# A change to a kernel

A Trainium2 kernel in raw Bass. Each change is traced through the code before it is run; then its result is given, and at the end why.

## The inputs

From the reference program:

~~~python
D_MODEL = 1024
BATCH = 1
SEQ = 1024
DEPTH = 1
GRID_W = 64
CONV_W = 512
CONV_K = 3
N_HEADS = 8
HEAD_DIM = 64
ATTN_W = N_HEADS * HEAD_DIM
WIN_R = 8
WIN_C = 16
Q_ROWS = 8
Q_COLS = 16
K_COLS = 32
N_CBLK = GRID_W // Q_COLS
NEG_INF = -1e30
N_BRANCH = 2
PROJ_W = 3 * CONV_W + 3 * ATTN_W + N_BRANCH * D_MODEL
N_EXPERTS = 32
TOP_K = 4
D_EXPERT = D_MODEL
SWIGLU_ALPHA = 1.702
SWIGLU_LIMIT = 7.0
MOE_BLOCK = 128
NORM_EPS = 1e-6
kernel_name = "hybrid_shortconv_natten_moe_block"
_drawn_inputs = setup_inputs
def setup_inputs(seed: int = 0) -> dict:
    key = jax.random.key(seed)
    ks = jax.random.split(key, 20)
    f32 = jnp.float32
    nrm = lambda k, shape, scale: jax.random.normal(k, shape, f32) * scale
    L, D, E, F = DEPTH, D_MODEL, N_EXPERTS, D_EXPERT
    return {
        'x': nrm(ks[0], (BATCH, SEQ, D), 1.0),
        'norm_mix': 1.0 + nrm(ks[1], (L, D), 0.01),
        'w_in': nrm(ks[2], (L, D, PROJ_W), D ** -0.5),
        'conv_w': nrm(ks[3], (L, CONV_K, CONV_W), CONV_K ** -0.5),
        'w_out_conv': nrm(ks[4], (L, CONV_W, D), CONV_W ** -0.5),
        'q_norm': 1.0 + nrm(ks[5], (L, HEAD_DIM), 0.01),
        'k_norm': 1.0 + nrm(ks[6], (L, HEAD_DIM), 0.01),
        'rpb': nrm(ks[7], (L, N_HEADS, 2 * WIN_R - 1, 2 * WIN_C - 1), 0.02),
        'w_out_attn': nrm(ks[8], (L, ATTN_W, D), ATTN_W ** -0.5),
        'w_o': nrm(ks[9], (L, D, D), D ** -0.5),
        'norm_ffn': 1.0 + nrm(ks[10], (L, D), 0.01),
        'w_router': nrm(ks[11], (L, D, E), D ** -0.5),
        'b_router': nrm(ks[12], (L, E), 0.01),
        'w_gate': nrm(ks[13], (L, E, D, F), D ** -0.5),
        'b_gate': nrm(ks[14], (L, E, F), 0.01),
        'w_up': nrm(ks[15], (L, E, D, F), D ** -0.5),
        'b_up': nrm(ks[16], (L, E, F), 0.01),
        'w_down': nrm(ks[17], (L, E, F, D), F ** -0.5),
        'b_down': nrm(ks[18], (L, E, D), 0.01),
    }
def setup_inputs(seed=0):
    import zlib
    import numpy as np
    out = dict(_drawn_inputs(seed))
    spreads = {}
    factors = {'q_norm': 7.264,
     'k_norm': 8.0,
     'rpb': 17.458,
     'b_gate': 8.0,
     'b_up': 21.606,
     'b_down': 8.0}
    for name, (base, spread) in spreads.items():
        noise = np.random.default_rng([zlib.crc32(name.encode()), seed]).standard_normal(out[name].shape)
        drawn = base * np.exp(spread * noise) if base else spread * noise
        out[name] = __import__('jax').numpy.asarray(drawn.astype(out[name].dtype))
    for name, factor in factors.items():
        out[name] = (out[name] * factor).astype(out[name].dtype)
    return out
~~~

## The kernel

This version passes the check below. Parts that the changes do not touch are left out, as marked.

~~~python
from contextlib import ExitStack
import numpy as np
import concourse.bass as bass
from concourse import mybir
F32 = mybir.dt.float32
F32R = mybir.dt.float32r
BF16 = mybir.dt.bfloat16
I32 = mybir.dt.int32
U32 = mybir.dt.uint32
ALU = mybir.AluOpType
ACT = mybir.ActivationFunctionType
AX = mybir.AxisListType
P = 128
D = 1024
S = 1024
KT = D // P
TT = S // P
CONV = 512
HEADS, HD = 8, 64
GRID_W, ROWS = 64, S // 64
WIN_R, WIN_C = 8, 16
QR, QC = 8, 16
# ... lines 23 to 28 left out
E, TOPK = 32, 4
SLOTS = 160
PICKS = 2 * P
# ... lines 32 to 46 left out
MSLOT = 4
WIN = 15 * 63 + 48
def layout(np_inputs):
    a = {k: np.asarray(v) for k, v in np_inputs.items()}
    cols = lambda v: np.ascontiguousarray(v.reshape(-1, P).T)
# ... lines 52 to 57 left out
    return {
        "x": a["x"][0], "nmix": cols(a["norm_mix"][0]), "w_in": a["w_in"][0],
# ... lines 60 to 63 left out
        "nffn": a["norm_ffn"], "nffnc": cols(a["norm_ffn"][0]), "w_r": a["w_router"][0], "b_r": a["b_router"],
# ... lines 65 to 83 left out
def build(nc, A, out):
    ctx = ExitStack()
    with ctx:
        def sem(name):
            return ctx.enter_context(nc.semaphore(name))
        def sb(name, shape, dt=F32, where=ctx):
            return where.enter_context(nc.sbuf_tensor(name, shape, dt))
        psum = ctx.enter_context(nc.psum_tensor("psum", [P, 8 * 512], F32))
        bank = [psum[:, 512 * i:512 * i + 512] for i in range(8)]
        h2_rows = nc.dram_tensor("h2_rows", [ROWS_OUT, D], F32).ap()
# ... lines 94 to 103 stand in the diff
        zero_bf = sb("zero_bf", [P, 2], BF16)
        br_b = sb("br_b", [P, E])
        nffnc = sb("nffnc", [P, KT])
        wr = sb("wr", [P, KT, E])
# ... lines 108 to 125 left out
        rows_bf = sb("rows_bf", [P, TT, E, 6], BF16)
# ... lines 127 to 138 left out
        ra, rb_ = ring[:, MSLOT, :], ring[:, MSLOT + 1, :]
# ... lines 140 to 207 left out
        moe = ExitStack()
        xg = sb("xg", [P, D], where=moe)
        xgb = sb("xgb", [P, QD], where=moe)
        aT_hi = sb("aT_hi", [P, KT, P], F32R, where=moe)
        aT_lo = sb("aT_lo", [P, KT, P], F32R, where=moe)
        aTb = sb("aTb", [P, 2, P], where=moe)
        xTb = sb("xTb", [P, 2, P], where=moe)
        gtb = sb("gtb", [P, QD], where=moe)
        gt = sb("gt", [P, D], where=moe)
        ut = sb("ut", [P, D], where=moe)
        st = sb("st", [P, D], where=moe)
        xT_hi = sb("xT_hi", [P, KT, P], F32R, where=moe)
        xT_lo = sb("xT_lo", [P, KT, P], F32R, where=moe)
        utb = sb("utb", [P, QD], where=moe)
        stb = sb("stb", [P, QD], where=moe)
        ys = sb("ys", [P, D], where=moe)
        ysb = sb("ysb", [P, QD], where=moe)
        brow_gu = sb("brow_gu", [P, 2 * D], BF16, where=moe)
        brow_d = sb("brow_d", [P, D], BF16, where=moe)
        pick = sb("pick", [P, TT, PICKS], BF16, where=moe)
        slot_col = sb("slot_col", [P, TT, 1], where=moe)
        base = sb("base", [P, 1], where=moe)
        islot = sb("islot", [P, 12], where=moe)
        itmp = sb("itmp", [P, 4, 2], where=moe)
        gsum = sb("gsum", [P, 2], where=moe)
        idx_new = sb("idx_new", [P, 2], U32, where=moe)
        idx_cur = sb("idx_cur", [P, 2], U32, where=moe)
        gate_cur = sb("gate_cur", [P, 2], where=moe)
        rows_new = sb("rows_new", [P, 4], where=moe)
# ... lines 237 to 242 stand in the diff
        def front_tile(n):
            place = tiles_vk if n < 2 * TT else tiles_q
            return [place[:, n % 2, i, :].rearrange("p (k t) -> p k t", k=KT) for i in range(2)]
        def front_hi(it):
            return (hi_vq, hi_k, hi_vq)[it // 2][:, 2 * (it % 2):2 * (it % 2) + 2, :].rearrange("p a n -> p (a n)")
        def front_lo(it):
            return lo_v[:, 2 * it:2 * it + 2, :].rearrange("p a n -> p (a n)") if it < 2 else ring_lo[:, it % MSLOT, :]
# ... lines 250 to 255 left out
        consts_in = sem("consts_in"); masks_in = sem("masks_in")
        tile_hi = sem("tile_hi"); tile_lo = sem("tile_lo"); front_hi_ok = sem("front_hi_ok"); front_lo_ok = sem("front_lo_ok")
        made = sem("made")
        pool_c = sem("pool_c")
        zero_out = sem("zero_out")
        x_in = [sem(f"x_in{i}") for i in range(2)]
        w_in = [sem(f"w_in{i}") for i in range(MSLOT)]
        xsq = sem("xsq"); xvar = sem("xvar"); xrs = sem("xrs"); xnorm = sem("xnorm")
        xtr = sem("xtr"); xev = sem("xev")
        proj = sem("proj")
        qsq = sem("qsq"); qred = sem("qred"); qvar = sem("qvar"); qrs = sem("qrs"); qnorm = sem("qnorm"); qtr = sem("qtr"); qev = sem("qev")
        gain_ok = sem("gain_ok"); gain_in = sem("gain_in")
        vev = sem("vev"); v_moved = sem("v_moved")
        win_in = sem("win_in"); bias_ok = sem("bias_ok")
        sc = sem("sc"); smin = sem("smin"); sexp = sem("sexp"); sinv = sem("sinv"); snorm = sem("snorm")
        ptr = sem("ptr"); pev = sem("pev"); pvd = sem("pvd"); oev = sem("oev")
        uev = sem("uev"); cmul = sem("cmul"); cconv = sem("cconv"); bmul = sem("bmul")
        mtile = sem("mtile"); msig = sem("msig"); h_hi_ok = sem("h_hi_ok"); h_lo_ok = sem("h_lo_ok"); gate_hi_ok = sem("gate_hi_ok"); gate_lo_ok = sem("gate_lo_ok"); mmul = sem("mmul"); madd = sem("madd"); mhi = sem("mhi"); mixd = sem("mixd")
        yo_hi_ok = sem("yo_hi_ok"); yo_lo_ok = sem("yo_lo_ok"); merge_hi_ok = sem("merge_hi_ok"); merge_lo_ok = sem("merge_lo_ok"); wo_hi_ok = sem("wo_hi_ok"); wo_lo_ok = sem("wo_lo_ok")
        e_mm = sem("e_mm"); xe_in = [sem(f"xe_in{i}") for i in range(2)]; e_x1 = sem("e_x1"); e_sq = sem("e_sq"); e_var = sem("e_var"); e_rs = sem("e_rs")
        e_xn = sem("e_xn"); e_tr = sem("e_tr"); e_ht = sem("e_ht"); e_lg = sem("e_lg"); e_lc = sem("e_lc"); e_mx = sem("e_mx"); e_ix = sem("e_ix")
        x1_out = [sem(f"x1_out{i}") for i in range(2)]; h2_out = [sem(f"h2_out{i}") for i in range(2)]
# ... lines 278 to 283 stand in the diff
        g_atr = sem("g_atr"); g_ahi = sem("g_ahi"); g_alo = sem("g_alo"); g_d = sem("g_d"); g_y = sem("g_y")
        g_xtr = sem("g_xtr"); g_xhi = sem("g_xhi"); g_xlo = sem("g_xlo")
        g_base = sem("g_base"); g_col = sem("g_col"); g_pick = sem("g_pick"); g_imm = sem("g_imm"); g_ich = sem("g_ich"); g_rows = sem("g_rows")
        g_shift = sem("g_shift"); g_copy = sem("g_copy"); g_free = sem("g_free")
        g_gat = sem("g_gat"); g_gatb = sem("g_gatb"); g_sc = sem("g_sc"); g_scb = sem("g_scb")
        held = sem("held")
        items = []
        wk = A["w_in"].rearrange("(k p) n -> p k n", p=P)
        for c0 in (2560, 2048, 1536):
            for kh in range(2):
                items.append([(wk[:, 4 * kh:4 * kh + 4, c0:c0 + 512], 0, 4, 512)])
# ... lines 295 to 303 left out
        for k2 in range(4):
            items.append([(wo[:, 2 * k2:2 * k2 + 2, :], 0, 2, D)])
        NI = len(items)
        landed, total = [], [0] * MSLOT
        for n, it in enumerate(items):
            total[n % MSLOT] += 16 * len(it)
            landed.append(total[n % MSLOT])
        IT_CONV, IT_MERGE, IT_WO = 6, 14, 46
        def item_view(n, off, k, w):
            return ring[:, n % MSLOT, off:off + k * w].rearrange("p (k n) -> p k n", k=k)
        def wait_item(e, n):
            e.wait_ge(w_in[n % MSLOT], landed[n])
# ... lines 316 to 338 left out
        def hold(e, s, value):
            e.wait_ge(s, value)
            e.sem_inc(held, 1)
        block = ctx.enter_context(nc.Block())
        @block.sync
        def _(e):
            e.dma_start(xt[0], A["x"][0:P, :]).then_inc(x_in[0], 16)
            e.dma_start(xt[1], A["x"][P:2 * P, :]).then_inc(x_in[1], 16)
            for dst, src in ((nmix[:, :], A["nmix"]), (convw[:, :], A["convw"]),
                             (gain[:, :], A["qkgain"]), (br_b[:, :], A["b_r"].to_broadcast([P, E])), (nffnc[:, :], A["nffnc"]),
                             (wr[:, :, :], A["w_r"].rearrange("(k p) n -> p k n", p=P))):
                e.dma_start(dst, src).then_inc(consts_in, 16)
            def load_item(n):
                if n >= MSLOT:
                    wait_read(e, n - MSLOT)
                for src, off, k, w in items[n]:
                    e.dma_start(item_view(n, off, k, w), src).then_inc(w_in[n % MSLOT], 16)
# ... lines 356 to 365 left out
            for dst in (out, h2_rows):
                for r in (S, S + P):
                    e.dma_start(dst[r:r + P, :], zeros).then_inc(zero_out, 16)
# ... lines 369 to 391 left out
            def load_gate_up(p, c0, k, ex):
                _, slot, _, _ = chunk_at(p, c0)
                for j, w in enumerate((wg, wu)):
                    src = w[:, bass.ds(ex, 1), k:k + 1, :].rearrange("p e k n -> p (e k n)")
                    e.dma_start(ring[:, slot, D * j:D * j + D], src).then_inc(g_w[slot], 16)
            for t in range(TT):
                if t == 0:
                    e.wait_ge(oev, pairs)
                    e.wait_ge(mixd, 16)
                    e.dma_start(gain_row, A["nffn"].to_broadcast([P, D])).then_inc(gain_in, 16)
# ... lines 402 to 415 left out
            def load_down(p, c0, c, ex):
                _, slot, _, _ = chunk_at(p, c0)
                for j in range(2):
                    src = wd[:, bass.ds(ex, 1), 2 * c + j:2 * c + j + 1, :].rearrange("p e k n -> p (e k n)")
                    e.dma_start(ring[:, slot, D * j:D * j + D], src).then_inc(g_w[slot], 16)
# ... lines 421 to 426 left out
            def load_bias_d(ex):
                e.dma_start(brow_d[0:3, :], bias_parts[2, :, bass.ds(ex, 1), :].rearrange("i e n -> i (e n)")).then_inc(g_bd, 16)
                e.dma_start(brow_d[QT:QT + 3, 512:D], bias_parts[2, :, bass.ds(ex, 1), 512:D].rearrange("i e n -> i (e n)")).then_inc(g_bd, 16)
# ... lines 430 to 475 left out
        def _(e):
            e.sem_inc(g_free, 1)
# ... lines 478 to 497 left out
            r2 = rows_bf[:, :, :, :].rearrange("p t e c -> p (t e) c")
# ... lines 499 to 515 left out
            for hp in range(HEADS // 2):
# ... lines 517 to 521 left out
                for v in range(6):
                    rb, cv = v // 3, v % 3
                    r0, c0 = (4, 0)[rb], (16, 8, 0)[cv]
                    for i in range(2):
# ... lines 526 to 528 left out
                            e.wait_ge(smin, 2 * (8 * (hp - 1) + LAST_USE[v + 3]) + i + 1)
                        e.tensor_tensor(bias[:, 2 * (v % 3) + i, :].rearrange("p (r c) -> p r c", r=KR),
                                        masks[:, v, :].rearrange("p (r c) -> p r c", r=KR),
                                        win[:, i, r0:r0 + KR, c0:c0 + KC], ALU.subtract).then_inc(bias_ok, 1)
            for t in range(TT):
# ... lines 534 to 542 stand in the diff
            e.wait_ge(x1_out[0], 16 * TT // 2)
            e.wait_ge(x1_out[1], 16 * TT // 2)
            def pick_tokens(n, many=TT):
                hold(e, g_col, n)
                hold(e, g_imm, n)
                for t in range(many):
                    e.tensor_scalar(pick[:, t, :], iota_bf[:, :], slot_col[:, t, :], None, ALU.is_equal).then_inc(g_pick, 1)
# ... lines 550 to 572 left out
            with e.Fori(0, n_loop) as p:
# ... lines 574 to 579 left out
                e.sem_inc(g_free, 1)
            for i in range(2):
                scatter(n_loop + i)
                scattered(n_loop + i)
                e.sem_inc(g_free, 1)
# ... lines 585 to 592 left out
        def _(e):
            e.sem_inc(g_warm, 1)
            e.sem_inc(g_y, 2)
# ... lines 596 to 602 left out
            def round_front(it):
# ... lines 604 to 606 left out
                e.activation(front_hi(it), ring[:, it % MSLOT, :], ACT.Copy).then_inc(front_hi_ok, 1)
# ... lines 608 to 623 left out
            def transposed(n):
# ... lines 625 to 629 left out
                else:
                    for i in range(2):
                        rb, r = (2 * t + i) // QR, (2 * t + i) % QR
                        dst = qkT[:, 4:8, 512 * rb:512 * rb + 512].rearrange("p h (b q) -> p h b q", b=4)[:, :, :, QC * r:QC * r + QC]
# ... lines 634 to 679 left out
            def round_gate_weights(n):
# ... lines 681 to 683 left out
                e.activation(gate_hi[:, n % 2, :], ring[:, (IT_MERGE + 2 * n) % MSLOT, :], ACT.Copy).then_inc(gate_hi_ok, 1)
            def round_merge_weights(n):
# ... lines 686 to 688 left out
                e.activation(merge_hi[:, :], ring[:, (IT_MERGE + 2 * n + 1) % MSLOT, 0:D], ACT.Copy).then_inc(merge_hi_ok, 1)
# ... lines 690 to 702 left out
            def round_out_weights(j):
                wait_item(e, IT_WO + j)
                e.wait_ge(mtile, (58, 62, 64, 64)[j])
                slot = ring[:, (IT_WO + j) % MSLOT, :]
# ... lines 707 to 741 left out
            def gate_exp(t):
                e.wait_ge(f_nm, t + 1)
                e.activation(ev[:, t, :], top_v[:, t, 0:TOPK], ACT.Exp, bias=negmax[:, t:t + 1], scale=1.0,
                             accum_out=esum[:, t:t + 1]).then_inc(f_exp, 1)
            for t in range(TT):
                e.wait_ge(e_x1, 2 * t + 2)
# ... lines 748 to 756 stand in the diff
                    e.wait_ge(g_chunk, at - SPLIT + 1)
                e.wait_ge(g_w[slot], 32 * uses + 32)
                e.activation(w_hi[:, hs, :], ring[:, slot, :], ACT.Copy).then_inc(g_hi, 1)
            def round_rows(n, hi, small, at, at_b):
                e.wait_ge(g_xtr, n + 1)
                e.activation(small[:, :, :].rearrange("p i t -> p (i t)"), bank[at_b][:, 0:PICKS], ACT.Copy)
                for i in range(2):
                    e.activation(hi[:, 4 * i:4 * i + 4, :], bank[at + i][:, :].rearrange("p (k t) -> p k t", k=4), ACT.Copy).then_inc(g_xhi, 1)
# ... lines 765 to 769 left out
            def act_rows(n, hb, at, at_b, hi=aT_hi, small=aTb):
# ... lines 771 to 773 left out
                for i in range(2):
                    e.activation(hi[:, 4 * i:4 * i + 4, :], bank[at + i][:, :].rearrange("p (k t) -> p k t", k=4), ACT.Copy).then_inc(g_ahi, 1)
            def y_out(n1, hb):
                e.wait_ge(g_free, n1 + 1)
                e.wait_ge(g_shift, n1 + 1)
                e.wait_ge(g_d, 2 * n1 + 1)
                e.activation(ys[:, 0:512], bank[4][:, :], ACT.Copy, scale=gate_cur[:, 0:1]).then_inc(g_y, 1)
                with e.If(hb > 0):
# ... lines 782 to 788 stand in the diff
                round_weights(0, k, True)
            e.activation(warm[:, :], half[:, 0:1], ACT.Sigmoid)
            for k in range(SPLIT, GU_CHUNKS):
                round_weights(0, k, False)
            round_weights(0, 8, False)
# ... lines 794 to 797 left out
            round_weights(0, 8 + 1, False)
            sigmoid(0, hb0)
            with e.Fori(0, n_loop) as p:
# ... lines 801 to 804 left out
                round_weights(p, 8 + 2, False)
# ... lines 806 to 808 left out
                for k in range(3, 7):
                    round_weights(p, 8 + k, False)
                act_rows(p, hb, 4, 7)
                for k in range(7, GU_CHUNKS):
                    round_weights(p, 8 + k, False)
                for c in range(3):
                    round_weights(p, 16 + c, False)
                sigmoid(p + 1, hbn)
                round_weights(p, 16 + 3, False)
                round_rows(p + 2, xT_hi, xTb, 0, 2)
                round_weights(p, 12 + 8, False)
                round_weights(p, 12 + 9, False)
# ... lines 821 to 823 left out
            round_weights(n_loop, 8 + 2, False)
            y_out(n_loop, hbl)
            for k in range(3, 7):
                round_weights(n_loop, 8 + k, False)
            act_rows(n_loop, hbm, 4, 7)
            round_weights(n_loop, 8 + 7, False)
# ... lines 830 to 845 left out
            e.activation(ys[:, 512:D], bank[6][:, :], ACT.Copy, scale=gate_cur[:, 0:1]).then_inc(g_y, 1)
        @block.vector
        def _(e):
            def x_norm(t):
                e.wait_ge(xsq, t + 1)
                e.tensor_scalar(var[:, t:t + 1], ss[:, t:t + 1], 1.0 / D, EPS, ALU.mult, ALU.add).then_inc(xvar, 1)
# ... lines 852 to 863 left out
            e.sem_inc(g_shift, 1)
            def row_terms():
# ... lines 866 to 883 left out
                e.tensor_tensor(row_step[:, 1:2], quarter[:, 3:4], row_base[:, 1:2], ALU.subtract).then_inc(rows_ok, 1)
            def moe_bias(i):
# ... lines 886 to 888 left out
                elif i < 4:
                    e.wait_ge(bias_dv, 2 * i - 1)
                    e.tensor_tensor(bias_rest, bias_in if i == 1 else bias_rest, bias_bf[i - 1], ALU.subtract).then_inc(bias_dv, 1)
                    e.wait_ge(bias_dv, 2 * i)
                    e.tensor_copy(bias_bf[i], bias_rest).then_inc(bias_dv, 1)
            def rest_of_front(it):
                e.wait_ge(front_hi_ok, it + 1)
                e.tensor_tensor(front_lo(it), ring[:, it % MSLOT, :], front_hi(it).bitcast(F32), ALU.subtract).then_inc(front_lo_ok, 1)
            def rest_of_tile(n):
                t, (hi, lo) = n % TT, front_tile(n)
                e.wait_ge(tile_hi, n)
                e.tensor_tensor(lo, hT[:, :, P * t:P * t + P], hi.bitcast(F32), ALU.subtract).then_inc(tile_lo, 1)
# ... lines 901 to 950 left out
            def attn_out(n):
# ... lines 952 to 955 left out
                dst = oT[:, hp, :].rearrange("p (r c) -> p r c", c=GRID_W)
# ... lines 957 to 972 left out
            def conv_products(m0, m1):
                nonlocal taps
                for m in range(m0, m1):
                    j, part, hf = m // 6, (m % 6) // 2, m % 2
                    cols = slice(512 * hf, 512 * hf + 512)
                    if part == 1:
                        e.wait_ge(proj, 3 * TT + m + 1)
                        e.wait_ge(uev, 2 * j + hf + 1)
                        e.tensor_tensor(u[j % 2][:, cols], bank[m % 2][:, :], u[j % 2][:, cols], ALU.mult).then_inc(cmul, 1)
                    if part == 2:
# ... lines 983 to 985 left out
                        e.tensor_tensor(ypre[:, j, cols], bank[m % 2][:, :], ypre[:, j, cols], ALU.mult).then_inc(bmul, 1)
# ... lines 987 to 1005 left out
            def rest_of_gate_weights(n):
                e.wait_ge(gate_hi_ok, n + 1)
                s = (IT_MERGE + 2 * n) % MSLOT
                e.tensor_tensor(ring_lo[:, s, :], ring[:, s, :], gate_hi[:, n % 2, :].bitcast(F32), ALU.subtract).then_inc(gate_lo_ok, 1)
            def rest_of_merge_weights(n):
                e.wait_ge(merge_hi_ok, n + 1)
                s = (IT_MERGE + 2 * n + 1) % MSLOT
                e.tensor_tensor(ring_lo[:, s, 0:D], ring[:, s, 0:D], merge_hi[:, :].bitcast(F32), ALU.subtract).then_inc(merge_lo_ok, 1)
            def rest_of_rows_in(hf):
                if hf == 0:
                    e.wait_ge(proj, 3 * TT + 23)
                for k in range(KT):
                    e.wait_ge(h_hi_ok, 8 * hf + k + 1)
                    e.tensor_tensor(h_lo[hf][:, k, :], hT[:, k, HALF[hf]], h_hi[hf][:, k, :].bitcast(F32), ALU.subtract).then_inc(h_lo_ok, 1)
            def rest_of_branches(hf):
                for k in range(KT):
                    e.wait_ge(yo_hi_ok, 8 * hf + k + 1)
                    branch = (ypre, oT)[k // 4]
                    e.tensor_tensor(yo_lo[hf][:, k, :], branch[:, k % 4, HALF[hf]], yo_hi[hf][:, k, :].bitcast(F32), ALU.subtract).then_inc(yo_lo_ok, 1)
            def rest_of_out_weights(j):
                e.wait_ge(wo_hi_ok, j + 1)
                s = (IT_WO + j) % MSLOT
                if j < 2:
                    e.tensor_tensor(ring_lo[:, s, :], ring[:, s, :], gate_hi[:, j, :].bitcast(F32), ALU.subtract).then_inc(wo_lo_ok, 1)
                else:
                    e.tensor_tensor(ring_lo[:, s, :].rearrange("p (a n) -> p a n", a=4), ring[:, s, :].rearrange("p (a n) -> p a n", a=4),
                                    wo_hi_late[:, 4 * j - 8:4 * j - 4, :].bitcast(F32), ALU.subtract).then_inc(wo_lo_ok, 1)
# ... lines 1033 to 1037 left out
            for n in range(16):
# ... lines 1039 to 1055 left out
                e.tensor_tensor(mixed_lo[hf][:, d, :], tmp[2], mixed_hi[:, d, HALF[hf]].bitcast(F32), ALU.subtract).then_inc(mixd, 1)
# ... lines 1057 to 1070 left out
            def link(ins):
                chain[0] += 1
                ins.then_inc(f_dve, 1)
                e.wait_ge(f_dve, chain[0])
# ... lines 1075 to 1085 left out
            def routed(t):
# ... lines 1087 to 1090 left out
                link(e.tensor_reduce(rt[:, t, :], oh[:, t, :, :].rearrange("p k e -> p e k"), AX.X, ALU.add))
                e.tensor_copy(routed_bf[:, t, :], rt[:, t, :]).then_inc(f_bf, 1)
            def gates_of(t):
                e.wait_ge(f_exp, t + 2)
                link(e.reciprocal(einv[:, t:t + 2], esum[:, t:t + 2]))
                link(e.tensor_tensor(gk[:, :, :], ev[:, t:t + 2, :], einv[:, t:t + 2, None].to_broadcast([P, 2, TOPK]), ALU.mult))
                link(e.tensor_tensor(ohg[:, :, :, :].rearrange("p t k e -> p (t k) e"), oh[:, t:t + 2, :, :].rearrange("p t k e -> p (t k) e"),
                                     gk[:, :, :].rearrange("p t k -> p (t k)")[:, :, None].to_broadcast([P, 2 * TOPK, E]), ALU.mult))
                link(e.tensor_reduce(gsm[:, 0, :, :], ohg[:, :, :, :].rearrange("p t k e -> p t e k"), AX.X, ALU.add))
                link(e.tensor_copy(rows_bf[:, t:t + 2, :, 3], gsm[:, 0, :, :]))
                link(e.tensor_tensor(gsm[:, 1, :, :], gsm[:, 0, :, :], rows_bf[:, t:t + 2, :, 3], ALU.subtract))
                link(e.tensor_copy(rows_bf[:, t:t + 2, :, 4], gsm[:, 1, :, :]))
                link(e.tensor_tensor(rows_bf[:, t:t + 2, :, 5], gsm[:, 1, :, :], rows_bf[:, t:t + 2, :, 4], ALU.subtract))
                e.sem_inc(f_gate, 1)
            e.wait_ge(made, 9)
            for t in range(TT):
# ... lines 1107 to 1117 left out
                e.tensor_scalar(var[:, t:t + 1], ss[:, t:t + 1], 1.0 / D, EPS, ALU.mult, ALU.add).then_inc(e_var, 1)
# ... lines 1119 to 1127 left out
                                       op0=ALU.mult, op1=ALU.mult).then_inc(e_xn, 1)
                if 0 < t < TT - 1:
                    logits_out(t - 1)
                    top(t - 1)
# ... lines 1132 to 1137 stand in the diff
            logits_out(TT - 1)
            top(TT - 1)
            routed(TT - 1)
            e.wait_ge(f_slot, 1)
            for t in range(3, TT - 1):
                e.tensor_scalar(pick[:, t, :], iota_bf[:, :], slot_col[:, t, :], None, ALU.is_equal).then_inc(g_pick, 1)
            e.wait_ge(f_pe, 2)
            link(e.tensor_tensor(count[:, :], bank[0][:, E:2 * E], pos[:, TT - 1, :], ALU.add))
            link(e.tensor_tensor(pos[:, TT - 1, :], bank[0][:, 0:E], pos[:, TT - 1, :], ALU.add))
            e.tensor_tensor(slot_col[:, TT - 1:, 0], pos[:, TT - 1:, 0], rt[:, TT - 1:, 0], ALU.mult).then_inc(f_slot, 1)
            e.wait_ge(f_slot, 2)
            e.tensor_scalar(pick[:, TT - 1, :], iota_bf[:, :], slot_col[:, TT - 1, :], None, ALU.is_equal).then_inc(g_pick, 1)
            e.tensor_scalar(first_b[:, :], count[0:1, 0:1], float(P), None, ALU.is_gt).then_inc(f_first, 1)
            def row_numbers(n, at):
                e.wait_ge(g_imm, n + 1)
                k = 4 * (n - 1)
                e.tensor_copy(islot[:, :], bank[at][:, 0:12]).then_inc(g_ich, 1)
                e.wait_ge(g_ich, k + 1)
                i6 = islot[:, :].rearrange("p (b c) -> p b c", b=2)
# ... lines 1157 to 1166 left out
                e.sem_inc(g_ich, 1)
            def rest_of_weights(p, c0):
                at, slot, hs, _ = chunk_at(p, c0)
                e.wait_ge(g_hi, at + 1)
                e.tensor_tensor(w_lo[:, hs, :], ring[:, slot, :], w_hi[:, hs, :].bitcast(F32), ALU.subtract).then_inc(g_lo, 1)
            def rest_of_rows(n, hi, lo, at):
                e.wait_ge(g_xhi, 2 * n + 2)
                for i in range(2):
                    e.tensor_tensor(lo[:, 4 * i:4 * i + 4, :], bank[at + i][:, :].rearrange("p (k t) -> p k t", k=4),
                                    hi[:, 4 * i:4 * i + 4, :].bitcast(F32), ALU.subtract).then_inc(g_xlo, 1)
# ... lines 1177 to 1181 left out
            def evacuate(n, hb):
# ... lines 1183 to 1186 left out
                e.tensor_scalar(gt[:, :], psum[:, 0:D], LIMIT, None, ALU.min).then_inc(g_ev, 1)
                e.wait_ge(g_gu, 2 * n + 2)
                e.tensor_scalar(ut[:, :], psum[:, D:2 * D], LIMIT, -LIMIT, ALU.min, ALU.max).then_inc(g_ev, 1)
# ... lines 1190 to 1198 left out
            def rest_of_act(n, at, hi=aT_hi, lo=aT_lo):
                e.wait_ge(g_ahi, 2 * n + 2)
                for i in range(2):
                    e.tensor_tensor(lo[:, 4 * i:4 * i + 4, :], bank[at + i][:, :].rearrange("p (k t) -> p k t", k=4),
                                    hi[:, 4 * i:4 * i + 4, :].bitcast(F32), ALU.subtract).then_inc(g_alo, 1)
            def shift_rows(n, last):
                e.wait_ge(g_free, n + 2)
                e.wait_ge(g_copy, 2 * n + 2)
                e.tensor_copy(idx_cur[:, :], rows_cur[:, 0:2])
                e.tensor_copy(gate_cur[:, :], rows_cur[:, 2:4]).then_inc(g_shift, 1)
                if not last:
                    e.wait_ge(g_shift, n + 2)
                    e.tensor_copy(rows_cur[:, :], rows_next[:, :]).then_inc(g_copy, 1)
                    e.wait_ge(g_copy, 2 * n + 3)
                    e.wait_ge(g_rows, n + 3)
                    e.tensor_copy(rows_next[:, :], rows_new[:, :]).then_inc(g_copy, 1)
            link(e.memset(npass[:, :], 1.0))
            for i in range(1, -(-S // SLOTS)):
                link(e.scalar_tensor_tensor(out=npass[:, :], in0=count[:, :], scalar=float(SLOTS * i), in1=npass[:, :], op0=ALU.is_gt, op1=ALU.add))
            def first_numbers():
                e.wait_ge(f_num, 1)
                link(e.tensor_copy(islot[:, 0:6], bank[6][:, 0:6]))
                i3 = islot[:, 0:6].rearrange("p (b c) -> p b c", b=2)
                e.tensor_tensor(itmp[:, 0, :], i3[:, :, 0], i3[:, :, 1], ALU.add)
                link(e.tensor_tensor(itmp[:, 1, :], i3[:, :, 2], row_step[:, :], ALU.mult))
                e.tensor_tensor(itmp[:, 2, :], itmp[:, 0, :], unit_row[:, :], ALU.mult)
                link(e.tensor_tensor(itmp[:, 3, :], itmp[:, 1, :], row_base[:, :], ALU.add))
                e.tensor_tensor(rows_cur[:, 0:2], itmp[:, 2, :], itmp[:, 3, :], ALU.add)
# ... lines 1227 to 1241 stand in the diff
            for d in (1, 2, 4, 8, 16):
                link(e.tensor_tensor(scan[:, 1 - cur, 16:], scan[:, cur, 16:], scan[:, cur, 16 - d:16 + E - d], ALU.add))
                cur = 1 - cur
            pinc = scan[:, cur, 16:]
            link(e.tensor_tensor(pexc[:, :], pinc, npass[:, :], ALU.subtract))
            link(e.tensor_scalar(pexc[:, :], pexc[:, :], float(SLOTS), None, ALU.mult))
            pid, expert, left, has_b = (pass_c[:, i:i + 1] for i in range(4))
            link(e.tensor_scalar(pid, dum[:, 0:1], float(-DUMMY), None, ALU.add))
            link(e.tensor_scalar(pass_e[:, 0, :], pinc, pid, None, ALU.is_le))
            link(e.tensor_reduce(expert, pass_e[:, 0, :], AX.X, ALU.add))
            link(e.tensor_scalar(pass_e[:, 1, :], iota_f[:, 0:E], expert, None, ALU.is_equal))
            link(e.tensor_tensor(pass_e[:, 2, :], count[:, :], pexc[:, :], ALU.add))
            link(e.tensor_tensor(pass_e[:, 3, :], pass_e[:, 1, :], pass_e[:, 2, :], ALU.mult))
# ... lines 1255 to 1271 stand in the diff
                    e.tensor_scalar(pick[:, t, :], iota_bf[:, :], slot_col[:, t, :], None, ALU.is_equal).then_inc(g_pick, 1)
# ... lines 1273 to 1283 stand in the diff
            for k in range(5, GU_CHUNKS):
                rest_of_weights(0, k)
            n_loop = e.value_load(table[0:1, 2 * NT:2 * NT + 1], min_val=1, max_val=MAX_PASSES - 1)
            hb0 = e.value_load(table[0:1, NT:NT + 1], min_val=0, max_val=1)
            rest_of_weights(0, 8)
            rest_of_rows(1, xT_hi, xT_lo, 4)
            evacuate(0, hb0)
            row_numbers(2, 7)
            with e.Fori(0, n_loop) as p:
# ... lines 1293 to 1295 left out
                for k in range(1, 4):
                    rest_of_weights(p, 8 + k)
                swiglu(p, hb)
                rest_of_weights(p, 8 + 4)
                slots_of(p + 3, exn)
                for k in range(5, 7):
                    rest_of_weights(p, 8 + k)
                rest_of_act(p, 4)
                for k in range(7, GU_CHUNKS):
                    rest_of_weights(p, 8 + k)
                for c in range(2):
                    rest_of_weights(p, 16 + c)
                evacuate(p + 1, hbn)
                for c in range(2, 4):
                    rest_of_weights(p, 16 + c)
                rest_of_rows(p + 2, xT_hi, xT_lo, 0)
                shift_rows(p, False)
                row_numbers(p + 3, 6)
                rest_of_weights(p, 12 + 8)
            hbm = e.value_load(table[0:1, bass.ds(n_loop + NT, 1)], min_val=0, max_val=1)
            hbe = e.value_load(table[0:1, bass.ds(n_loop + (NT + 1), 1)], min_val=0, max_val=1)
            for k in range(1, 4):
                rest_of_weights(n_loop, 8 + k)
            swiglu(n_loop, hbm)
            for k in range(4, 7):
                rest_of_weights(n_loop, 8 + k)
            rest_of_act(n_loop, 4)
            rest_of_weights(n_loop, 8 + 7)
# ... lines 1324 to 1335 left out
        def _(e):
            e.sem_inc(g_d, 2)
# ... lines 1338 to 1354 left out
            for g in range(3):
                for t in range(TT):
# ... lines 1357 to 1366 left out
                    for k in range(KT):
# ... lines 1368 to 1372 left out
                        else:
                            if k % 4 == 0:
                                e.wait_ge(front_lo_ok, it + 1)
                            hi, lo = front_tile(n)
# ... lines 1377 to 1491 left out
            def router(t):
# ... lines 1493 to 1495 left out
                dst = bank[6][:, E * (t % 2):E * (t % 2) + E]
# ... lines 1497 to 1515 left out
            def out_products(t, i, ks):
                for k in ks:
                    j, at = k // 2, D * (k % 2) + 512 * i
# ... lines 1519 to 1522 left out
                    w_rest = ring_lo[:, (IT_WO + j) % MSLOT, at:at + 512]
                    dst, hi = bank[2 * (t % 2) + i][:, :], mixed_hi[:, k, P * t:P * t + P]
                    e.matmul(dst, hi, w_up, start=(k == 0), stop=False)
                    e.matmul(dst, hi, w_rest, start=False, stop=False)
                    ins = e.matmul(dst, lo, w_up, start=False, stop=(k == KT - 1))
# ... lines 1528 to 1544 left out
                    if i == 0:
                        h2_transpose(t - 1)
                router(t - 1)
                positions(t - 2)
            h2_transpose(TT - 1)
# ... lines 1550 to 1569 stand in the diff
                e.wait_ge(g_rows, n)
                for b in range(2):
                    for t in range(TT):
                        ins = e.matmul(bank[at][:, 6 * b:6 * b + 6], pick[:, t, P * b:P * b + P],
                                       rows_bf[:, t, bass.ds(ex, 1), :].rearrange("p e c -> p (e c)"), start=(t == 0), stop=(t == TT - 1))
                ins.then_inc(g_imm, 1)
# ... lines 1576 to 1585 left out
            def product(dst, hi, lo, w_up, w_rest, start, stop):
                e.matmul(dst, hi, w_up, start=start, stop=False)
                e.matmul(dst, hi, w_rest, start=False, stop=False)
                return e.matmul(dst, lo, w_up, start=False, stop=stop)
            def gate_up(p, c0, k, extra, b, hi=xT_hi, lo=xT_lo, small=xTb, halves=False, aside=None):
                at, _, hs, _ = chunk_at(p, c0)
                e.wait_ge(g_hi, at + 1)
                for i in range(4):
                    if halves and i == 2:
                        e.wait_ge(g_ev, 2 * p + 2)
                    if hi is aT_hi and k == 0 and i == 3:
                        e.wait_ge(table_ok, 1)
                    e.matmul(bank[i][:, :], hi[:, k, :], w_hi[:, hs, 512 * i:512 * i + 512], start=(k == 0), stop=False)
                for i in range(4):
                    e.matmul(bank[i][:, :], lo[:, k, :], w_hi[:, hs, 512 * i:512 * i + 512], start=False, stop=False)
                if aside:
                    aside()
                if extra:
                    with e.If(b > 0):
                        for kb in extra:
                            pair = ring[:, (c0 + kb - k) % NSLOT, :].rearrange("p (g n) -> p g n", g=2)
# ... lines 1607 to 1612 stand in the diff
                ins.then_inc(g_chunk, 1)
            def gate_up_bias(n, b):
                hold(e, g_bgu, 64 * n + 64)
                with e.If(b > 0):
                    for j in range(4):
# ... lines 1618 to 1632 left out
            def down(p, c0, c, b, aside=None):
                at, slot, hs, _ = chunk_at(p, c0)
                e.wait_ge(g_hi, at + 1)
                with e.If(b > 0):
                    for k in (2 * c, 2 * c + 1):
                        off = D * (k % 2)
                        for j in range(4):
                            e.matmul(bank[7][QT * j:QT * j + QT, 0:QD], aTb[:, k % 2, QT * (k // 2):QT * (k // 2) + QT],
                                     ring[:, slot, off + QD * j:off + QD * j + QD], start=(k == 0), stop=False)
                halves = [(k, h, D * (k % 2) + 512 * h) for k in (2 * c, 2 * c + 1) for h in range(2)]
                for k, h, at0 in halves:
                    e.matmul(bank[4 + h][:, :], aT_hi[:, k, :], w_hi[:, hs, at0:at0 + 512], start=(k == 0), stop=False)
                for k, h, at0 in halves:
                    e.matmul(bank[4 + h][:, :], aT_lo[:, k, :], w_hi[:, hs, at0:at0 + 512], start=False, stop=False)
                if aside:
                    aside()
                e.wait_ge(g_lo, at + 1)
                for k, h, at0 in halves:
                    ins = e.matmul(bank[4 + h][:, :], aT_hi[:, k, :], w_lo[:, hs, at0:at0 + 512], start=False, stop=False)
# ... lines 1652 to 1658 left out
                    e.matmul(bank[4 + h][:, :], ones_bf[QT * h:QT * h + 3, :], brow_d[QT * h:QT * h + 3, 512 * h:512 * h + 512], start=False, stop=True).then_inc(g_d, 1)
            def extra_of(k):
                return (k - 1, k) if k % 2 else ()
            e.wait_ge(f_first, 1)
# ... lines 1663 to 1678 stand in the diff
            n_loop = e.value_load(table[0:1, 2 * NT:2 * NT + 1], min_val=1, max_val=MAX_PASSES - 1)
            ex2 = e.value_load(table[0:1, 2:3], min_val=0, max_val=E - 1)
            e.wait_ge(g_xhi, 4)
            slot_rows(2, ex2, 7)
            with e.Fori(0, n_loop) as p:
                e.wait_ge(g_ev, 2 * p + 1)
                e.wait_ge(g_xlo, 2 * p + 4)
# ... lines 1686 to 1692 left out
                gate_up(p, 8, 0, (), None, halves=True, aside=load_flags)
                hbn, hb = flags["hbn"], flags["hb"]
                for k in range(1, 4):
                    gate_up(p, 8 + k, k, extra_of(k), hbn)
                act_transpose(p, hb, 4, 7)
                for k in range(4, GU_CHUNKS):
                    gate_up(p, 8 + k, k, extra_of(k), hbn)
                gate_up_bias(p + 1, hbn)
                e.wait_ge(g_alo, 2 * p + 2)
                for c in range(D_CHUNKS):
                    down(p, 16 + c, c, hb, aside=third_expert if c == 1 else None)
# ... lines 1704 to 1710 left out
            def last_gate_up(ks, b):
                for k in ks:
                    gate_up(n_loop, 8 + k, k, extra_of(k), b)
# ... lines 1714 to 1728 left out
            def last_down(b):
                def part(c, h, small):
                    at, slot, hs, _ = chunk_at(n_loop, 20 + c)
                    if h == 0:
                        e.wait_ge(g_lo, at + 1)
# ... lines 1734 to 1759 left out
            e.wait_ge(g_xlo, 2 * n_loop + 4)
# ... lines 1761 to 1786 left out
~~~

## The check

Each version is built for the chip and then run in the instruction-level simulator with its race detector on. The run must end, and the outputs must be finite and agree with the reference within bounds. A version can fail by a data race, a semaphore race, a deadlock, NaN or inf, wrong values, a read of memory that it has not written, or a refusal by the build. The simulator fills memory that was never written with NaN and refuses most reads of bytes that still belong to an earlier tile. The race detector takes semaphore waits and drains, with what follows from them, as order. Queue order serves between TensorE's matmuls and transposes, except in the row-tile case below; on another engine it does not order a compute instruction's write after an earlier compute instruction's read, whatever the distance. It also counts as data races, when nothing orders them, two engines on one PSUM bank and 32-partition quadrant, reads included; two matmuls from different row tiles of one tiling mode into one bank and quadrant; and two Pool instructions in which different Q7 cores both read or both write the same 16 partitions, the cores being counted from each operand's start partition. A wait on an engine's compute instruction covers its earlier compute instructions. Most reads of SBUF or PSUM bytes last written under another tensor's name are refused, padding included.

## Change 1, to the kernel above

~~~diff
--- before.py
+++ after.py
@@ -94,10 +94,12 @@
         bias_parts = nc.dram_tensor("bias_parts", [3, 3, E, D], BF16).ap()
         h2_quarters = h2_rows.rearrange("r (j c) -> (r j) c", j=4)
         out_quarters = out.rearrange("r (j c) -> (r j) c", j=4)
+        sb("ring_pad", [P, 72])
         parts = ExitStack()
         ring_lo = sb("ring_lo", [P, NSLOT, CH], F32R, where=parts)
         parts.close()
         ring = sb("ring", [P, NSLOT, CH])
+        sb("ring_end", [P, 56])
         ident = sb("ident", [P, P])
         ones_bf = sb("ones_bf", [P, P], BF16)
         tri_bf = sb("tri_bf", [P, P], BF16)
@@ -237,6 +239,7 @@
         rows_next = sb("rows_next", [P, 4], where=moe)
         rows_cur = sb("rows_cur", [P, 4], where=moe)
         warm = sb("warm", [P, 1], where=moe)
+        sb("w_pad", [P, 152], where=moe)
         w_hi = sb("w_hi", [P, SPLIT, CH], F32R, where=moe)
         w_lo = sb("w_lo", [P, SPLIT, CH], F32R, where=moe)
         moe.close()
@@ -278,6 +281,7 @@
         f_dve = sem("f_dve"); f_nm = sem("f_nm"); f_exp = sem("f_exp"); f_pe = sem("f_pe"); f_bf = sem("f_bf"); f_gate = sem("f_gate"); f_slot = sem("f_slot"); f_col = sem("f_col"); f_row = sem("f_row"); table_ok = sem("table_ok"); f_first = sem("f_first"); f_num = sem("f_num")
         bias_ld = sem("bias_ld"); bias_dv = sem("bias_dv"); bias_st = sem("bias_st"); rows_ok = sem("rows_ok")
         g_w = [sem(f"g_w{i}") for i in range(NSLOT)]
+        first_lo = sem("first_lo")
         g_warm = sem("g_warm"); g_hi = sem("g_hi"); g_lo = sem("g_lo"); g_chunk = sem("g_chunk")
         g_bgu = sem("g_bgu"); g_bd = sem("g_bd")
         g_gu = sem("g_gu"); g_ev = sem("g_ev"); g_sig = sem("g_sig"); g_mul = sem("g_mul"); g_act = sem("g_act")
@@ -534,9 +538,15 @@
                 e.wait_ge(e_var, t + 1)
                 e.tensor_tensor(rstd[:, t:t + 1], var[:, t:t + 1], half[:, 0:1], ALU.pow).then_inc(e_rs, 1)
             e.memset(ysb[:, :], 0.0).then_inc(made, 1)
+            def first_rest(h):
+                e.wait_ge(g_hi, 1)
+                cols = slice(D * h, D * h + D)
+                e.tensor_tensor(w_lo[:, 0, cols], ring[:, 0, cols], w_hi[:, 0, cols].bitcast(F32), ALU.subtract).then_inc(first_lo, 1)
+            first_rest(0)
             e.wait_ge(f_slot, 1)
             for t in range(3):
                 e.tensor_scalar(pick[:, t, :], iota_bf[:, :], slot_col[:, t, :], None, ALU.is_equal).then_inc(g_pick, 1)
+            first_rest(1)
             e.wait_ge(h2_out[0], 16 * TT // 2)
             e.wait_ge(h2_out[1], 16 * TT // 2)
             e.wait_ge(zero_out, 64)
@@ -748,9 +758,8 @@
                 if t:
                     e.wait_ge(e_sq, t)
                 e.activation(junk_e, xe[t % 2], ACT.Square, accum_out=ss[:, t:t + 1]).then_inc(e_sq, 1)
-                if t:
+                if 0 < t < TT - 1:
                     gate_exp(t - 1)
-            gate_exp(TT - 1)
             def round_weights(p, c0, fresh):
                 at, slot, hs, uses = chunk_at(p, c0)
                 if not fresh:
@@ -782,7 +791,11 @@
                     e.activation(ysb[:, :], bank[7][:, 0:QD], ACT.Copy, scale=gate_cur[:, 1:2])
                 e.wait_ge(g_d, 2 * n1 + 2)
                 e.activation(ys[:, 512:D], bank[5][:, :], ACT.Copy, scale=gate_cur[:, 0:1]).then_inc(g_y, 1)
-            for k in range(MSLOT):
+            round_weights(0, 0, True)
+            gate_exp(TT - 2)
+            round_weights(0, 1, True)
+            gate_exp(TT - 1)
+            for k in range(2, MSLOT):
                 round_weights(0, k, True)
             round_rows(0, aT_hi, aTb, 4, 7)
             for k in range(MSLOT, SPLIT):
@@ -1132,6 +1145,8 @@
                     routed(t - 1)
                 if t in (3, 5):
                     gates_of(t - 3)
+                if t == TT - 2:
+                    gates_of(TT - 4)
             e.wait_ge(f_pe, 1)
             link(e.tensor_copy(pos[:, :, :], bank[7][:, 0:TT * E].rearrange("p (t e) -> p t e", t=TT)))
             e.tensor_tensor(slot_col[:, 0:TT - 1, 0], pos[:, 0:TT - 1, 0], rt[:, 0:TT - 1, 0], ALU.mult).then_inc(f_slot, 1)
@@ -1227,15 +1242,12 @@
                 e.tensor_tensor(idx_new[:, :], itmp[:, 2, :], itmp[:, 3, :], ALU.add).then_inc(g_rows, 1)
             def first_gates():
                 e.wait_ge(g_imm, 1)
-                link(e.tensor_copy(islot[:, 6:12], bank[6][:, 8:14]))
+                link(e.tensor_copy(islot[:, 6:12], bank[5][:, 0:6]))
                 i3 = islot[:, 6:12].rearrange("p (b c) -> p b c", b=2)
                 link(e.tensor_tensor(gsum[:, :], i3[:, :, 0], i3[:, :, 1], ALU.add))
                 e.tensor_tensor(rows_cur[:, 2:4], gsum[:, :], i3[:, :, 2], ALU.add).then_inc(g_copy, 1)
             first_numbers()
-            gates_of(TT - 4)
-            gates_of(TT - 2)
-            rest_of_weights(0, 0)
-            first_gates()
+            e.sem_inc(g_lo, 1)
             link(e.memset(scan[:, :, :], 0.0))
             link(e.tensor_copy(scan[:, 0, 16:], npass[:, :]))
             cur = 0
@@ -1255,17 +1267,16 @@
             link(e.tensor_reduce(left, pass_e[:, 3, :], AX.X, ALU.add))
             link(e.scalar_tensor_tensor(out=left, in0=pid, scalar=float(-SLOTS), in1=left, op0=ALU.mult, op1=ALU.add))
             e.tensor_scalar(has_b, left, float(P), None, ALU.is_gt).then_inc(f_col, 1)
-            rest_of_rows(0, aT_hi, aT_lo, 4)
+            gates_of(TT - 2)
             e.wait_ge(f_row, 2)
             link(e.tensor_scalar(table[:, 0:NT], bank[3][0:1, 0:NT], float(E - 1), None, ALU.min))
             link(e.tensor_copy(table[:, NT:2 * NT], bank[3][0:1, P:P + NT]))
             link(e.tensor_scalar(table[:, 2 * NT:], pinc[0:1, E - 1:E], -2.0, None, ALU.add))
             e.sem_inc(table_ok, 1)
             e.memset(base[:, :], 0.0)
-            rest_of_weights(0, 1)
             link(e.tensor_tensor(rt2[:, :, :], pos[:, :, :], pexc[:, None, :].to_broadcast([P, TT, E]), ALU.add))
             link(e.tensor_tensor(slot_of[:, :, :], rt2[:, :, :], rt[:, :, :], ALU.mult))
-            rest_of_weights(0, 2)
+            rest_of_rows(0, aT_hi, aT_lo, 4)
             def first_picks(n, ts):
                 e.wait_ge(g_col, n)
                 for t in ts:
@@ -1273,11 +1284,13 @@
             ex1 = e.value_load(table[0:1, 1:2], min_val=0, max_val=E - 1)
             slots_of(1, ex1)
             first_picks(1, range(TT))
-            rest_of_weights(0, 3)
+            rest_of_weights(0, 1)
+            first_gates()
             row_numbers(1, 7)
             e.wait_ge(g_rows, 2)
             e.tensor_copy(rows_next[:, :], rows_new[:, :]).then_inc(g_copy, 1)
-            rest_of_weights(0, 4)
+            for k in range(2, 5):
+                rest_of_weights(0, k)
             ex2 = e.value_load(table[0:1, 2:3], min_val=0, max_val=E - 1)
             slots_of(2, ex2)
             first_picks(2, range(4, TT))
@@ -1550,20 +1563,19 @@
             router(TT - 1)
             positions(TT - 2)
             last_positions()
-            def first_sums(c0, at):
+            def first_sums(c0, dst):
                 for b in range(2):
                     for t in range(TT):
-                        ins = e.matmul(bank[6][:, at + 3 * b:at + 3 * b + 3], pick[:, t, P * b:P * b + P], rows_bf[:, t, 0, c0:c0 + 3],
+                        ins = e.matmul(dst[:, 3 * b:3 * b + 3], pick[:, t, P * b:P * b + P], rows_bf[:, t, 0, c0:c0 + 3],
                                        start=(t == 0), stop=(t == TT - 1))
                 return ins
             e.wait_ge(g_pick, TT)
-            first_sums(0, 0).then_inc(f_num, 1)
-            e.wait_ge(f_gate, TT // 2)
-            first_sums(3, 8).then_inc(g_imm, 1)
+            first_sums(0, bank[6][:, 0:6]).then_inc(f_num, 1)
             def pass_rows():
                 e.wait_ge(f_col, 1)
                 e.matmul(bank[3][0:1, 0:P], pass_c[:, 1:2], ident[:, :], start=True, stop=True).then_inc(f_row, 1)
                 e.matmul(bank[3][0:1, P:2 * P], pass_c[:, 3:4], ident[:, :], start=True, stop=True).then_inc(f_row, 1)
+            pass_rows()
             gu_bias = brow_gu[0:3, :].rearrange("i (j n) -> i j n", j=2)
             def slot_rows(n, ex, at):
                 e.wait_ge(g_pick, TT * n + TT)
@@ -1607,6 +1619,8 @@
                             for j in range(4):
                                 e.matmul(bank[6][QT * j:QT * j + QT, :].rearrange("p (g n) -> p g n", g=2), small[:, kb % 2, QT * (kb // 2):QT * (kb // 2) + QT],
                                          pair[:, :, QD * j:QD * j + QD], start=(kb == 0), stop=False)
+                if hi is aT_hi and k == 0:
+                    e.wait_ge(first_lo, 2)
                 e.wait_ge(g_lo, at + 1)
                 for i in range(4):
                     ins = e.matmul(bank[i][:, :], hi[:, k, :], w_lo[:, hs, 512 * i:512 * i + 512], start=False, stop=False)
@@ -1663,16 +1677,18 @@
             hb0 = e.value_load(first_b[0:1, 0:1], min_val=0, max_val=1)
             def first_gate_up(b):
                 rows_transpose(0, 4, 7)
-                pass_rows()
-                e.wait_ge(g_copy, 1)
                 for k in range(GU_CHUNKS):
                     if k % 4 == 0:
                         e.wait_ge(g_xlo, 1 + k // 4)
                     gate_up(0, k, k, (k,), b, aT_hi, aT_lo, aTb)
-                    if k == 2:
+                    if k == 0:
+                        e.wait_ge(f_gate, TT // 2)
+                        e.wait_ge(g_xlo, 2)
+                        first_sums(3, bank[5][:, 0:6]).then_inc(g_imm, 1)
                         ex1 = e.value_load(table[0:1, 1:2], min_val=0, max_val=E - 1)
                         slot_rows(1, ex1, 7)
                     if k == 6:
+                        e.wait_ge(g_copy, 1)
                         rows_transpose(1, 4, 7)
                 gate_up_bias(0, b)
             first_gate_up(hb0)
~~~

### Trace

Step 1. Hunks in order.
- Line 94: adds `ring_pad` (72 floats, 288 B) and `ring_end` (56 floats, 224 B) around `ring`.
- Line 237: adds `w_pad` (152 floats, 608 B) before `w_hi`/`w_lo`.
- Line 278: new semaphore `first_lo`.
- Line 534 (Pool): `first_rest(0)` and `first_rest(1)` write `w_lo[:, 0]` in two column halves.
- Line 748 (ACT): the loop runs `gate_exp(t - 1)` only for t = 1..6, and the trailing `gate_exp(TT - 1)` goes.
- Line 782 (ACT): the order becomes weights 0, `gate_exp(6)`, weights 1, `gate_exp(7)`, weights 2 and on.
- Line 1132 (DVE): `gates_of(4)` moves into t = 6.
- Line 1227 (DVE): `first_gates` reads bank 5 columns 0:6. `rest_of_weights(0, 0)` is replaced by `sem_inc(g_lo, 1)`, and `first_gates` leaves this place.
- Lines 1255 and 1273 (DVE): `gates_of(6)` and `rest_of_rows(0)` move, and `first_gates()` now follows `first_picks(1, range(TT))`.
- Line 1550 (PE): gate sums leave the early position, and `pass_rows()` moves there.
- Line 1607 (PE): waits `first_lo` 2 on chunk 0.
- Line 1663 (PE): gate sums go to bank 5 after chunk 0, `slot_rows(1)` moves to k = 0, and the `g_copy` wait moves to k = 6.

Step 2. Space. The pads add 1120 B per partition. The total cannot be formed, because many allocations are left out. `ring_lo` still closes before `ring` opens, with both after `ring_pad`, so their alias is unchanged.

Step 3. Is the Pool rest of chunk 0 ordered? It reads `ring[:, 0]` and `w_hi[:, 0]` after `e.wait_ge(g_hi, 1)`, and ACT raises that after its own `g_w` wait. The two halves are columns 0:1024 and 1024:2048, each raising `first_lo`. PE reads `w_lo` slot 0 after `e.wait_ge(first_lo, 2)`. The next writer of slot 0 follows `g_hi` for a chunk whose ACT copy waited `g_chunk` for chunk 0, and `g_chunk` comes after PE's wait. This fp32 subtract on SBUF operands is legal on Pool, and no PSUM is touched. The loader's wait before refilling ring slot 0 is left out.

Step 4. Does `sem_inc(g_lo, 1)` upset counts? It gives value 1 in place of the removed instruction. `rest_of_weights(0, 1)` then gives 2, for which PE waits with at = 1. Only the DVE raises `g_lo`, so each threshold has one source.

Step 5. Moved exponentials: can they deadlock? `gates_of(4)` waits `f_exp` 6. ACT reaches `gate_exp(5)` at t = 6, which wants `f_nm` 6 from `top(5)`, and DVE issues that earlier in the same trip. `gates_of(0)` wants 2 and `gates_of(2)` wants 4, both reached. `gates_of(6)` wants 8: ACT needs only ring loads 0 and 1 plus `f_nm` 7 and 8, produced before the DVE gets there. The four `f_gate` increments remain, and no cycle forms.

Step 6. Does the earlier `w_hi` slot 0 write hit a live old tensor? It formerly followed `f_nm` 8. Now it follows the last Square, and slot 1 follows `f_nm` 7. `w_pad` shifts these against earlier tensors whose allocation lines are left out, so nothing can be decided here.

Step 7. `pass_rows` early. PE waits `f_col` 1, which DVE raises after `first_numbers`. That needs only `f_num`, raised just before on PE. Bank 3 was last read by DVE for token tile 7, earlier than `f_col`. DVE reads the rows after `f_row` 2, and PE's i = 3 matmul into bank 3 waits `table_ok`. This order holds.

Step 8. Bank 5 for the gate sums. `rows_transpose(0, 4, 7)` fills banks 4, 5 and 7. ACT reads them up to `g_xhi` 2. DVE waits that and reads banks 4 and 5 up to `g_xlo` 2. PE's `e.wait_ge(g_xlo, 2)` precedes `first_sums(3, bank[5][:, 0:6])`, so no collision arises. DVE reads bank 5 after `g_imm` 1, and the next transpose into it waits `g_copy` 1. `slot_rows(1, ex1, 7)` writes bank 7 after ACT's read, covered by the same wait. `ex1` is loaded after `table_ok`.

Step 9. The sums' other operand is `pick`. What keeps the pass 0 picks intact until the gate sums read them?
- Writers of pass 0: Pool t = 0..2 and DVE t = 3..7, each raising `g_pick`, 8 in all.
- Readers: `first_sums(0, ...)`, then `first_sums(3, ...)`, both `pick[:, t, P * b:P * b + P]`.
- Next writer: DVE `first_picks(1, range(TT))`, which overwrites all eight t with no second buffer, since `pick` is `[P, TT, PICKS]`.

In the old order DVE ran `first_gates()` with `e.wait_ge(g_imm, 1)` long before `first_picks(1, ...)`. That wait covered PE's last read of the pass 0 picks.

Step 10. The new DVE order is `gates_of(6)`, `wait f_row 2`, table, `rest_of_rows(0)`, `ex1` load, `slots_of(1, ex1)`, `first_picks(1, range(TT))`, `rest_of_weights(0, 1)`, `first_gates()`. The only printed wait inside `first_picks` is `e.wait_ge(g_col, n)` with n = 1, raised for the new `slot_col`. The `g_imm` 1 wait now comes after the eight writes. On PE, `first_sums(3, ...)` stands behind all of chunk 0 and `g_xlo` 2. DVE raises `g_xlo` 2 immediately before `slots_of` and the picks. Thus DVE may write `pick[:, 0, :]` while PE is still in chunk 0 or reading t = 0 for the gates.

Step 11. Could an earlier wait serve instead? `f_row` 2 covers `first_sums(0, ...)`, issued before `pass_rows`, but not the later gate sums. `table_ok` and `g_xlo` run from DVE to PE, the wrong direction. `slots_of` is left out. A wait there for `g_pick` would protect `slot_col` but would not cover PE's gate-sum reads of `pick`; a `g_imm` wait would close the gap. `pick_tokens` on Pool needs `hold(e, g_col, n)` and also `hold(e, g_imm, n)`, so the printed code does not treat `g_col` as implying `g_imm`.

Step 12. Contrast pass 2: `first_picks(2, range(4, TT))` follows `row_numbers(1, 7)`, whose wait is `g_imm` 2, and that covers `slot_rows(1)`. Only pass 1 lost its cover. If the write wins, the pass 0 gates are summed with pass 1's selections, so values would be wrong as well.

Step 13. Remaining: `first_gates` writes `islot` 6:12 under `link` and finishes through `g_copy` before `row_numbers(1)` reaches `islot`? Its last tensor_tensor reads `islot` unlinked, and `row_numbers` then rewrites `islot` after `e.wait_ge(g_imm, 2)`. That wait gives no order behind DVE's unlinked read: `slot_rows(1)` on PE does not depend on `g_copy`. The check says queue order off TensorE does not order a write after an earlier read. Before the change, several later `link` waits lay between. Now `row_numbers(1, 7)` follows at once, a second write-after-read with no covering wait.

Step 14. Weighing. No deadlock is found and counts agree. Two accesses look unordered: `pick` overwritten against PE's gate sums, and `islot` overwritten behind its own reader. Both are data races and come in the first pass, ahead of any value comparison. The remaining doubt is an unseen `g_imm` wait in `slots_of` and the unseen allocations. The forecast is a data race.

Verdict before the run: it fails with a data race (chance of passing: 9 in 100).

### Result

The version failed with a data race.

~~~text
RaceCondition: Single-core race (core 0)
WRITE(pick) without proper synchronization with prior op READ(pick) which is PE instruction #3051, but this WRITE is only synchronized with PE instructions through #3038.
Prior Instruction I-8103 :  PE Matmult wait:S[g_xlo]>=2 out=[dt.float32@psum_set+2560:[[4096, 128], [1, 3]]] in=[dt.bfloat16@rows_bf_set+3:[[1536, 128], [1, 3]], dt.bfloat16@pick_set:[[2048, 128], [1, 128]]] start_tensor_calc=True stop_tensor_calc=False tile_size=(128, 128) tile_position=(0, 0) 
Current Instruction I-3981 : DVE TensorScalarPtr wait:S[g_col]>=1 out=[dt.bfloat16@pick_set:[[2048, 128], [1, 256]]] in=[dt.bfloat16@iota_bf_set:[[256, 128], [1, 256]], dt.float32@slot_col_set:[[8, 128], [1, 1]]] op0=AluOpType.is_equal reverse0=False op1=AluOpType.bypass reverse1=False apply_transpose=False is_tensor_scalar_addr=False is_scalar_tensor_tensor=False is_tensor_tensor_scan=False negate_second_output=False  update:S[g_pick]++1
~~~

## Trying a fix

Steps 9 and 10 found it: DVE's I-3981, held only by `g_col` 1, rewrites `pick`; its PE cover ends at #3038, short of gate-sum read #3051. `first_picks` needs `g_imm` n, as `pick_tokens` has. Step 13's `islot` slip needs `g_copy` 1 after `first_gates()`.

~~~diff
--- before.py
+++ after.py
@@ -1280,4 +1280,5 @@
             def first_picks(n, ts):
                 e.wait_ge(g_col, n)
+                e.wait_ge(g_imm, n)
                 for t in ts:
                     e.tensor_scalar(pick[:, t, :], iota_bf[:, :], slot_col[:, t, :], None, ALU.is_equal).then_inc(g_pick, 1)
@@ -1287,4 +1288,5 @@
             rest_of_weights(0, 1)
             first_gates()
+            e.wait_ge(g_copy, 1)
             row_numbers(1, 7)
             e.wait_ge(g_rows, 2)
~~~

`g_imm` 1 follows PE's last gate sum, whose needs, among them `f_gate` 4, `g_xlo` 2, `table_ok` and `first_lo` 2, do not depend on the pass 1 picks, so no cycle forms. `g_copy` 1 puts the last `islot` read before its rewrite and orders the second `g_copy` increment behind the first. No count or space changes. The risk is a hidden second fault in left-out allocations or waits, which keeps the chance below certainty. Chance of passing: 80 in 100.

The patched version passed the check.

The run confirms that both waits together pass; it tests neither alone, so the `islot` fault stays unproven, and the patched version was not run on a chip. The patch cures the `pick` fault and keeps the change. It gives up the overlap of DVE's pass 1 picks with PE's chunk 0 and gate sums. For n = 2 the new `g_imm` wait repeats that of `row_numbers(1, 7)`. By the printed lines, calling `first_gates()` right after `rest_of_rows(0, aT_hi, aT_lo, 4)` would also put the `g_imm` 1 wait before the picks; that was not run.

## Why change 1 failed

The deciding rule, from the Trainium skill's architecture page: engines run independently and are ordered only by semaphores. Before the change, the wait in `first_gates()` stood well before the pass 1 picks and protected the single buffer. A chip could thus compute pass 0 gates from pass 1 picks; not run.

For `islot` the check's own rule applies: queue order on DVE does not put a write after an earlier read. Several `link` waits stood between the two before the change.

The trace in hindsight. Steps 9 to 11 decided it. The result settles Step 11's doubt: no wait in the left-out `slots_of` covers the gate sums.

Step 13's second fault, `row_numbers(1, 7)` rewriting `islot` behind the unlinked read in `first_gates`, follows from the printed lines but was never named by a message. The patched version closes it by the `g_copy` 1 wait.

Steps 2, 3 and 6 left allocations and the ring refill to unprinted lines; the pass of the patched version, which keeps those edits, shows no fault there in the simulator.

To carry over. When a consumer's wait is moved later, list every access that the wait used to order, on that engine and on any engine ordered behind it, and check that another wait still covers each; here a wait for a PSUM result also protected the single-buffered `pick` that the matmuls read.
